# A change to a kernel

A Trainium2 kernel in raw Bass. Each change is traced through the code before it is run; then its result is given, and at the end why.

## The inputs

From the reference program:

~~~python
D_MODEL = 1024
BATCH = 1
SEQ = 256
DEPTH = 2
GRID_W = 64
CTX_LEN = 256
HEAD_DIM = 64
N_Q_HEADS = 8
N_KV_HEADS = 2
Q_PER_KV = N_Q_HEADS // N_KV_HEADS
D_ATTN = N_Q_HEADS * HEAD_DIM
D_KV = N_KV_HEADS * HEAD_DIM
WINDOW = 128
BLOCK = 128
ROPE_THETA = 10000.0
D_SSM = D_MODEL // 2
SSM_GROUP = 16
N_SSM_GROUPS = D_SSM // SSM_GROUP
SSM_STATE = 64
D_IN = D_ATTN + 2 * D_KV + D_SSM + 2 * D_MODEL
D_FF = 2816
N_EXPERTS = 8
TOP_K = 2
D_FF_EXPERT = 3584
N_DENSE = (DEPTH + 1) // 2
N_MOE = DEPTH // 2
RMS_EPS = 1e-6
NEG_INF = -1e30
kernel_name = 'hybrid_dit_window_gqa_s5_moe'
_drawn_inputs = setup_inputs
def setup_inputs(seed: int = 0) -> dict:
    key = jax.random.key(seed)
    ks = iter(jax.random.split(key, 40))
    f32 = jnp.float32
    def nrm(shape, s):
        return s * jax.random.normal(next(ks), shape, f32)
    D = D_MODEL
    G, P, H = N_SSM_GROUPS, SSM_STATE, SSM_GROUP
    n_idx = jnp.arange(P, dtype=f32)
    return {
        'x': nrm((BATCH, SEQ, D), 1.0),
        'c': nrm((BATCH, D), 1.0),
        'ctx': nrm((BATCH, CTX_LEN, D), 1.0),
        'c_ctx': nrm((D,), 1.0),
        'w_mod': nrm((DEPTH, D, 6 * D), 0.5 * D ** -0.5),
        'b_mod': nrm((DEPTH, 6 * D), 0.02),
        'norm_g': 1.0 + nrm((DEPTH, 4, D), 0.02),
        'w_in': nrm((DEPTH, D, D_IN), D ** -0.5),
        'attn_sink': nrm((DEPTH, N_Q_HEADS), 0.5),
        'ssm_a_re': -0.5 + nrm((DEPTH, 2, G, P), 0.01),
        'ssm_a_im': math.pi * n_idx + nrm((DEPTH, 2, G, P), 0.01),
        'ssm_log_dt': jax.random.uniform(next(ks), (DEPTH, 2, G), f32, math.log(1e-3), math.log(1e-1)),
        'ssm_b_re': nrm((DEPTH, 2, G, P, H), (2.0 * H) ** -0.5),
        'ssm_b_im': nrm((DEPTH, 2, G, P, H), (2.0 * H) ** -0.5),
        'ssm_c_re': nrm((DEPTH, 2, G, H, P), (2.0 * P) ** -0.5),
        'ssm_c_im': nrm((DEPTH, 2, G, H, P), (2.0 * P) ** -0.5),
        'ssm_d': nrm((DEPTH, D_SSM), 1.0),
        'w_glu': nrm((DEPTH, D_SSM, D_SSM), D_SSM ** -0.5),
        'b_glu': nrm((DEPTH, D_SSM), 0.02),
        'w_branch_attn': nrm((DEPTH, D_ATTN, D), D_ATTN ** -0.5),
        'w_branch_ssm': nrm((DEPTH, D_SSM, D), D_SSM ** -0.5),
        'w_out': nrm((DEPTH, D, D), D ** -0.5),
        'w_ffn_gate': nrm((N_DENSE, D, D_FF), D ** -0.5),
        'w_ffn_up': nrm((N_DENSE, D, D_FF), D ** -0.5),
        'w_ffn_down': nrm((N_DENSE, D_FF, D), D_FF ** -0.5),
        'w_router': nrm((N_MOE, D, N_EXPERTS), D ** -0.5),
        'b_router': nrm((N_MOE, N_EXPERTS), 0.01),
        'w_exp_gate': nrm((N_MOE, N_EXPERTS, D, D_FF_EXPERT), D ** -0.5),
        'w_exp_up': nrm((N_MOE, N_EXPERTS, D, D_FF_EXPERT), D ** -0.5),
        'w_exp_down': nrm((N_MOE, N_EXPERTS, D_FF_EXPERT, D), D_FF_EXPERT ** -0.5),
    }
def setup_inputs(seed=0):
    import zlib
    import numpy as np
    out = dict(_drawn_inputs(seed))
    spreads = {}
    factors = {'attn_sink': 8.0, 'ssm_a_re': 6.668, 'b_glu': 8.0, 'b_router': 4.232}
    for name, (base, spread) in spreads.items():
        noise = np.random.default_rng([zlib.crc32(name.encode()), seed]).standard_normal(out[name].shape)
        drawn = base * np.exp(spread * noise) if base else spread * noise
        out[name] = __import__('jax').numpy.asarray(drawn.astype(out[name].dtype))
    for name, factor in factors.items():
        out[name] = (out[name] * factor).astype(out[name].dtype)
    return out
~~~

## The kernel

This version passes the check below. Parts that the changes do not touch are left out, as marked.

~~~python
from contextlib import ExitStack
import numpy as np
import concourse.bass as bass
from concourse import mybir
F = mybir.dt.float32
R = mybir.dt.float32r
I32 = mybir.dt.int32
ACT = mybir.ActivationFunctionType
ALU = mybir.AluOpType
AX = mybir.AxisListType.X
P = 128
L = 2
D = 1024
KT = D // P
N = 512
TT = N // P
CTX = 256
# ... lines 18 to 22 left out
G = 32
H = 16
T = 8
C = N // T
DFF = 2816
DFE = 3584
NE = 8
# ... lines 30 to 38 left out
def toks(l):
    return [0, 1, 2, 3] if l == 0 else [2, 3]
class Banks:
# ... lines 42 to 45 left out
    def begin(self, pe, key, bank, i=None, per=0):
        if self.uses[bank] > 0:
            pe.wait_ge(self.free[bank], self.uses[bank] if i is None else self.uses[bank] + i * per)
        self.uses[bank] += 1
        assert key not in self.emptied, key
        self.emptied[key] = (self.free[bank], self.uses[bank], per, bank)
    def end(self, ins, key, per=0):
        bank = self.emptied[key][3]
# ... lines 54 to 56 left out
    def end_unit(self, ins, key, unit, per=0):
        ins.then_inc(self.w_used, 1)
        self.filled[key] = (self.w_used, unit + 1, per)
    def wait(self, eng, key, i=None, turns_back=0):
        sem, count, per = self.filled[key]
        count -= turns_back * per
        eng.wait_ge(sem, count if i is None else count + i * per)
    def release(self, ins, key):
        ins.then_inc(self.emptied[key][0], 1)
    def released(self, eng, key, i=None, turns_back=0):
        sem, count, per, _ = self.emptied[key]
        count -= turns_back * per
        eng.wait_ge(sem, count if i is None else count + i * per)
class Chain:
    def __init__(self, eng, sem):
        self.eng, self.sem, self.n, self.off = eng, sem, 0, None
    def __call__(self, ins):
        ins.then_inc(self.sem, 1)
        self.n += 1
        self.eng.wait_ge(self.sem, self.n if self.off is None else self.n + self.off)
# ... lines 77 to 81 left out
        for nb in range(12):
# ... lines 83 to 94 left out
        for nb in range(2):
            rows(("pa", l, nb), a["w_branch_attn"][l], 0, 4, nb * 512, 512)
            rows(("pb", l, nb), a["w_branch_ssm"][l], 0, 4, nb * 512, 512)
        for nb in range(2):
# ... lines 99 to 116 left out
EC = 512
NEC = DFE // EC
MAXB = 11
# ... lines 120 to 129 left out
def build_program(nc, a, consts, out):
    units = weight_units(a)
    U = {u[0]: n for n, u in enumerate(units)}
    NU = len(units)
    eorder = moe_order()
    EUNITS = len(eorder)
    EU = {kc: n for n, kc in enumerate(eorder)}
    ctx = ExitStack()
    with ctx:
# ... lines 139 to 143 left out
        def sb(name, shape, dt, at):
            return nc.alloc_sbuf_tensor_at(name, shape, dt, offset=at)
        r_raw, r_split = region(3 * 8192), region(3 * 16384)
        r_x, r_ht, r_ot = region(16384), region(32768), region(16384)
# ... lines 148 to 150 left out
        raw = sb("raw", [P, 3, 2048], F, r_raw)
        split = sb("split", [P, 3, 2, 2048], R, r_split)
        X = sb("X", [P, TT, D], F, r_x)
        S = sb("ssm_state", [P, 2, G, C], F, r_x)
        STR = sb("ssm_out", [P, 2, 4, N], R, r_x)
        HT = sb("HT", [P, 2, KT, N], R, r_ht)
        XC = sb("block_in", [P, 2, KT, P], R, r_ht)
        XM = sb("block_in_f", [P, KT, P], F, r_ht + 8192)
        HB = sb("block_hidden", [P, 2, 2, 4, P], R, r_ht + 12288)
        YE = sb("block_out", [P, D], F, r_ht + 20480)
        SB = sb("block_silu", [P, 2, EC], F, r_ht + 24576)
        HE = sb("block_hidden_f", [P, 2, EC], F, r_ht + 28672)
        BM = sb("b_mod_rows", [2, L, 6 * D], F, r_ht)
# ... lines 164 to 169 stand in the diff
        GB = sb("gate_rows", [P, 2, D], F, r_gb)
        UC = sb("chunked_u", [P, G, C], F, r_gb)
        qT = sb("qT", [P, TT, 4, P], F, r_qk)
        kT = sb("kT", [P, N], F, r_qk + 8192)
        V = sb("V", [P, TT, P], F, r_qk + 10240)
        QS = sb("q_tok", [P, TT, 512], F, r_qs)
# ... lines 176 to 191 left out
        PUT = sb("put", [P, 2, P], F, r_qk + 3584)
        SLOT = sb("slot_of", [P, 2, MAXB + 1], F, r_qk + 4608)
        GB_ = sb("gate_of", [P, 2, MAXB + 1], F, r_qk + 4704)
        SEL = sb("selected", [P, 2, NE], F, r_qk + 4800)
# ... lines 196 to 202 stand in the diff
        SIL = sb("silu", [P, 2, 512], F, r_uy)
        HF = sb("hidden_f", [P, 2, 512], F, r_uy + 4096)
        PW = sb("powers", [P, 2, T + 1, G], F, r_small)
        BB = sb("b_bar", [P, 2, G, H], F, r_small + 2304)
        CC = sb("c_mat", [P, 2, G, H], F, r_small + 2304 + 4096)
        A8 = sb("a_chunk", [P, 2, 2, G], F, r_small + 2304 + 8192)
        PG = sb("powers_in_out", [P, 2, 2, T, G], F, r_small + 11008)
        BT = sb("b_bar_tmp", [P, 2, 512], F, r_small + 11008)
# ... lines 211 to 214 left out
        TM = sb("tmp", [P, 512], F, r_ring + 8192)
        CW = sb("cond_cols", [P, 2, KT, P], R, r_ring)
        STG = sb("stage", [P, 2, 512], F, r_ring)
        JUNK = sb("junk", [P, 2, D], F, r_ring)
        TN = sb("norm_tmp", [P, 2, 512], F, r_ring + 4096)
# ... lines 220 to 230 left out
        CT = small("consts", [P, 768 + 128])
        EYE = CT[:, 0:128]
# ... lines 233 to 241 left out
        SS = small("sumsq", [P, TT])
        RS = small("rstd", [P, TT])
# ... lines 244 to 248 left out
        RT = small("recur_tmp", [P, 2, 2, G])
# ... lines 250 to 256 left out
        BR = small("router_bias", [P, NE])
# ... lines 258 to 260 left out
        modrow = nc.dram_tensor("mod_rows", [L, 2, 6 * D], F).ap()
# ... lines 262 to 268 stand in the diff
        free = [sem(f"bank_free{i}") for i in range(8)]
        w_landed = [sem(f"w_landed{i}") for i in range(3)]
        w_round, w_split, w_used = sem("w_rounded"), sem("w_split"), sem("w_used")
        banks = Banks(full, free, w_used)
        dve_step, act_step, pool_step = sem("dve_step"), sem("act_step"), sem("pool_step")
# ... lines 274 to 276 left out
        ld_cols, ld_x, ld_gb, cols_ready = sem("ld_cols"), sem("ld_x"), sem("ld_gb"), sem("cols_ready")
        sq_done, ms_ready, rt_done = sem("sq_done"), sem("ms_ready"), sem("rt_done")
        xn_ready, ht_hi, ht_ready = sem("xn_ready"), sem("ht_hi"), sem("ht_ready")
# ... lines 280 to 292 left out
        y_zero, x_new, x_stored = sem("y_zero"), sem("x_new"), sem("x_stored")
# ... lines 294 to 301 left out
        ht_ready_at = {(0, 0): 8, (0, 1): 16, (1, 0): 24, (1, 1): 32}
        att_items = lambda l: [(t, h) for t in toks(l) for h in range(NH)]
# ... lines 304 to 311 stand in the diff
        block = ctx.enter_context(nc.Block())
        def unit_view(slot, part, nk, ncol):
            return split[:, slot, part, :].rearrange("p (a n) -> p a n", a=nk)
        @block.tensor
        def _(pe):
            def unit(key):
                n = U[key]
                pe.wait_ge(w_split, n + 1)
                nk = units[n][2]
# ... lines 321 to 325 left out
            def bank(i):
                return banks_t[i]
# ... lines 328 to 346 left out
            def columns(l):
                pe.wait_ge(ld_cols, 96 * (l + 1))
                banks.begin(pe, ("cols", l), 7)
                banks.end(nc.tensor.transpose(bank(7)[:, 0:100], CR[:, :], EYE[0:100, 0:100]), ("cols", l))
            def norm(l, n, tiles):
                pe.wait_ge(xn_ready, xn_ready_at[(l, n)])
                for k in range(KT):
                    key = ("norm", l, n, k)
# ... lines 355 to 361 stand in the diff
                for i, ukey in enumerate(keys):
                    w = unit(ukey)
                    nk = units[U[ukey]][2]
                    for t in tiles:
# ... lines 366 to 368 left out
                        for k in range(nk):
                            kk = i * nk + k
# ... lines 371 to 378 left out
            def inproj(l):
                pe.wait_ge(ht_ready, ht_ready_at[(l, 0)])
# ... lines 381 to 609 left out
            def ffn():
                base = U[("g", 0)]
# ... lines 612 to 639 left out
            def gather(name, i=None):
                pe.wait_ge(pick_ready, 1 if i is None else i + 2)
                for half in range(2):
                    b = 3 - half
                    banks.begin(pe, (name, half), b, i, MOE_USES[b])
# ... lines 645 to 651 stand in the diff
                for nb in range(2):
                    banks.released(pe, ("ye0", nb), done)
# ... lines 654 to 660 left out
            def block_turn(i):
                def eunit(kch):
                    n = NU + EU[kch]
                    pe.wait_ge(w_split, n + 1 + i * EUNITS)
                    nk = 2 if kch[0] == "d" else 4
# ... lines 666 to 684 left out
                def down(c):
                    banks.released(pe, ("he", c), i)
                    for h in range(2):
# ... lines 688 to 691 left out
                        last = (c, h) == (NEC - 1, 1)
# ... lines 693 to 722 left out
            def router():
# ... lines 724 to 735 left out
                o = bank(1)[:, 0:3 * NE].rearrange("p (t e) -> p t e", t=3)
# ... lines 737 to 739 left out
                nc.tensor.matmul(o[:, 2, :], ONES[:, :], SEL[:, 0, :], start=True, stop=False)
                ins = nc.tensor.matmul(o[:, 2, :], ONES[:, :], SEL[:, 1, :], start=False, stop=True)
# ... lines 742 to 748 stand in the diff
            for l in range(L):
                ssm_prep(l)
                columns(l)
                norm(l, 0, range(4))
# ... lines 753 to 760 left out
                if l == 0:
                    pe.wait_ge(ht_ready, ht_ready_at[(l, 1)])
                    ffn()
                else:
                    router()
                    pe.wait_ge(plan_ready, 1)
                    blocks = pe.value_load(PLANI[0:1, 0:1], min_val=NE, max_val=MAXB)
                    with pe.Fori(0, blocks) as i:
                        block_turn(i)
                    scatter("back_last", blocks - 1, blocks)
        @block.scalar
        def _(act):
# ... lines 773 to 779 stand in the diff
                    slot = full_u % 3
                    if i is None:
                        act.wait_ge(w_landed[slot], 16 * (u // 3 + 1))
                        if u >= 3:
                            act.wait_ge(w_used, u - 2)
                    else:
                        act.wait_ge(w_landed[slot], 16 * (full_u // 3 + 1) + i * (16 * EUNITS // 3))
                        act.wait_ge(w_used, full_u - 2 + i * EUNITS)
                    nc.scalar.activation(split[:, slot, 0, :], raw[:, slot, :], ACT.Copy).then_inc(w_round, 1)
                    rounded[0] += 1
# ... lines 790 to 796 left out
            def norm(l, n, tiles):
# ... lines 798 to 802 left out
                a0, a1 = tiles[0], tiles[-1] + 1
                nc.scalar.activation(RS[:, a0:a1], RS[:, a0:a1], ACT.Sqrt).then_inc(rt_done, 1)
            def norm_hi(l, n, c0):
                for k in range(KT):
                    banks.released(act, ("norm", l, n, k))
# ... lines 808 to 814 stand in the diff
                nc.scalar.activation(RS[:, a0:a1], RS[:, a0:a1], ACT.Sqrt).then_inc(rt_done, 1)
            def store_x(l, n):
                tiles = toks(l)
                act.wait_ge(x_new, x_new_at[(l, n)])
                if (l, n) == (1, 1):
# ... lines 820 to 828 stand in the diff
                nc.scalar.activation(ZS[:, 7, :], ZS[:, 6, :], ACT.Sin)
                nc.scalar.activation(ZS[:, 8, :], ZS[:, 6, :], ACT.Sin, scale=0.5).then_inc(sin_done, 1)
                act.wait_ge(ld_x, ld_x_at[(l, 0)])
                norm(l, 0, list(range(4)))
                norm_hi(l, 0, 0)
                round_to(U[("kv", l)] + 2)
# ... lines 835 to 854 left out
                for q in range(4):
                    banks.wait(act, ("uc", l, q))
                    banks.release(nc.scalar.activation(UC[:, 8 * q:8 * q + 8, :].rearrange("p a b -> p (a b)"),
                                                       banks_t[6 + q % 2][:, :], ACT.Copy), ("uc", l, q))
                for q in range(8):
                    for r in range(2):
                        banks.wait(act, ("gt", l, q, r))
# ... lines 862 to 867 stand in the diff
                for i in range(8):
                    round_to(U[("gate", l, i)] + 2)
                    for f in range(2):
                        banks.wait(act, ("gate", l, i, f))
# ... lines 872 to 945 left out
                act.dma_start(YK[:, c0 // P:TT, :], yscr[l, c0:N, :].rearrange("(t p) n -> p t n", p=P)).then_inc(ld_y, 16)
# ... lines 947 to 963 left out
                for nb in range(2):
                    round_to(U[("pb", l, nb)] + 2)
                    for f in range(4):
                        k = 8 * l + 4 * nb + f
                        act.wait_ge(m_f, k + 1)
                        nc.scalar.activation(HT[:, 0, 4 * nb + f, c0:N], MT1[:, f, c0:N], ACT.Copy).then_inc(m_hi, 1)
# ... lines 970 to 983 left out
                def ffn():
                    base = U[("g", 0)]
# ... lines 986 to 1009 left out
                def hidden_hi(c, i):
                    banks.wait(act, ("he", c), i)
                    if c >= 2:
                        banks_used = NU + EU[("d", c - 2, 1)] + 1
                        act.wait_ge(w_used, banks_used + i * EUNITS)
                    elif c == 1:
                        act.wait_ge(w_used, NU + EU[("d", NEC - 2, 1)] + 1 - EUNITS + i * EUNITS)
                    else:
                        act.wait_ge(w_used, NU + i * EUNITS)
# ... lines 1019 to 1025 stand in the diff
                        banks.wait(act, ("ge", c), i)
                        if c >= 2:
                            banks.released(act, ("ue", c - 2), i)
                        banks.release(nc.scalar.activation(SB[:, c % 2, :], banks_t[4 + c % 2][:, :], ACT.Silu), ("ge", c))
                        if c == 2:
                            banks.wait(act, "put", i)
                            banks.release(nc.scalar.activation(PUT[:, :, :].rearrange("p a b -> p (a b)"),
                                                               banks_t[2][:, 0:2 * P], ACT.Copy), "put")
                        if c > 0:
                            hidden_hi(c - 1, i)
                        round_to(EU[("u", c, 1)] + 2, i)
# ... lines 1037 to 1054 stand in the diff
                square_sums(l, "r1", YA, toks(l))
                store_x(l, 1)
        @block.vector
        def _(dve):
            chain = Chain(dve, dve_step)
# ... lines 1060 to 1066 stand in the diff
                    slot = full_u % 3
                    dve.wait_ge(w_round, full_u + 1 if i is None else full_u + 1 + i * EUNITS)
                    V_.tensor_tensor(split[:, slot, 1, :], raw[:, slot, :], split[:, slot, 0, :].bitcast(F),
                                     ALU.subtract).then_inc(w_split, 1)
                    split_n[0] += 1
            def lo(out_, src, hi, sem=None):
                ins = V_.tensor_tensor(out_, src, hi.bitcast(F), ALU.subtract)
                return ins.then_inc(sem, 1) if sem is not None else ins
# ... lines 1075 to 1116 left out
            def ssm_prep(l):
# ... lines 1118 to 1155 left out
                t0, t1 = (BT[:, r, :].rearrange("p (g h) -> p g h", g=G) for r in range(2))
# ... lines 1157 to 1171 left out
                V_.tensor_copy(A8[:, 1, 1, :], PW[:, 1, 8, :]).then_inc(prep_done, 1)
# ... lines 1173 to 1181 left out
            def rstd(l, n, tiles):
                k = norm_no[(l, n)]
                a0, a1 = tiles[0], tiles[-1] + 1
                dve.wait_ge(sq_done, k + 1)
                V_.tensor_scalar(RS[:, a0:a1], SS[:, a0:a1], 1.0 / D, EPS, ALU.mult, ALU.add).then_inc(ms_ready, 1)
                dve.wait_ge(rt_done, k + 1)
# ... lines 1188 to 1197 stand in the diff
                    banks.wait(dve, key)
                    kk = ht_ready_at[(l, n)] - 8 + k
                    if kk >= 2 and (l, n) != (1, 1):
                        dve.wait_ge(ht_ready, kk - 1)
                    dst = (lambda s: HTF[:, k, :]) if (l, n) == (1, 1) else (lambda s: TN[:, k % 2, s * CTX:(s + 1) * CTX])
                    for s in sorted({t // 2 for t in tiles}):
                        c = s * 32 + 16 * n + k
# ... lines 1205 to 1216 stand in the diff
                shape = dst(0).shape
                bc = lambda z: z.unsqueeze(1).unsqueeze(1).broadcast_to(list(shape))
                t0 = TM[:, 0:nh * 32].rearrange("p (a b c) -> p a b c", b=shape[2], c=32)
                t1 = TM[:, 256:256 + nh * 32].rearrange("p (a b c) -> p a b c", b=shape[2], c=32)
                chain(V_.tensor_tensor(dst(0), src(0), bc(c), ALU.mult))
                chain(V_.tensor_tensor(t0, src(1), bc(s), ALU.mult))
# ... lines 1223 to 1227 left out
                V_.tensor_tensor(dst(1), dst(1), t1, ALU.add).then_inc(done, 1)
# ... lines 1229 to 1284 left out
            def v_back(l, q):
# ... lines 1286 to 1296 stand in the diff
                def maxes(i):
                    t, h = items[i]
                    w = N if t >= 2 else CTX
# ... lines 1300 to 1325 left out
            def ssm_out(l):
                dve.wait_ge(ld_skip, 16 * (l + 1))
                chain(V_.tensor_tensor(DR[:, :, :], DR[:, :, :], EYE[0:H, 0:H].unsqueeze(1).broadcast_to([H, G, H]), ALU.mult))
                for q in range(9):
                    if q < 8:
# ... lines 1331 to 1333 left out
                        else:
                            banks.wait(dve, ("gate", l, 7, 1))
# ... lines 1336 to 1385 left out
            def merge_b(l, nb, f, c0):
# ... lines 1387 to 1393 left out
                lo(HT[:, 1, 4 * nb + f, c0:N], MT1[:, f, c0:N], HT[:, 0, 4 * nb + f, c0:N], m_ready)
            def residual(l, n):
                rstd(l, f"r{n}", toks(l))
# ... lines 1397 to 1405 stand in the diff
                for n, (kind, c) in enumerate(ffn_order(DFF // FC)):
                    split_to(base + n + 2)
                    if kind == "u":
# ... lines 1409 to 1431 left out
            def picks(dst, j, sem, gates=None):
                iota = TAB[:, 1, :]
                for t in range(2):
                    slot = SLOT[:, t, bass.ds(j, 1)]
# ... lines 1436 to 1440 left out
            def block_in(name, i=None):
                for half in range(2):
                    banks.wait(dve, (name, half), i)
                    for k in range(4):
                        kk = 4 * half + k
                        c = 32 + 16 + kk
                        ins = V_.tensor_scalar(XM[:, kk, :], banks_t[3 - half][:, k * P:(k + 1) * P],
                                               AF[:, 1, 1, kk:kk + 1], COLS[:, c:c + 1], ALU.mult, ALU.add)
                    banks.release(ins, (name, half))
                banks.released(dve, (name, 1), i)
                dve.wait_ge(xc_hi, 1 if i is None else i + 2)
                lo(XC[:, 1, :, :], XM[:, :, :], XC[:, 0, :, :], xc_ready)
            def add_block(name, i):
# ... lines 1454 to 1460 stand in the diff
                banks.wait(dve, ("he", c), i)
                dve.wait_ge(he_hi, c + 1 + i * NEC)
                banks.release(lo(HB[:, c % 2, 1, :, :].rearrange("p a b -> p (a b)"), banks_t[2 + c % 2][:, :],
                                 HB[:, c % 2, 0, :, :].rearrange("p a b -> p (a b)")), ("he", c))
            def block_turn(i):
                for c in range(NEC):
# ... lines 1467 to 1479 left out
                    banks.release(V_.tensor_tensor(HE[:, c % 2, :], banks_t[6 + c % 2][:, :], SB[:, c % 2, :], ALU.mult),
                                  ("ue", c))
# ... lines 1482 to 1488 stand in the diff
                banks.release(V_.tensor_tensor(LG[:, :, :], banks_t[0][:, 0:2 * NE].rearrange("p (t e) -> p t e", t=2),
                                               BR[:, :].unsqueeze(1).broadcast_to([P, 2, NE]), ALU.add), "router")
# ... lines 1491 to 1524 left out
            def plan():
# ... lines 1526 to 1553 left out
                V_.tensor_copy(PLANI[:, :], PLAN[:, :]).then_inc(plan_ready, 1)
            for l in range(L):
# ... lines 1556 to 1568 left out
                if l == 0:
                    ffn()
                    for t in range(TT):
                        for nb in range(2):
                            banks.released(dve, ("fd", DFF // FC - 1, t, nb))
# ... lines 1574 to 1588 stand in the diff
                        for nb in range(2):
                            banks.released(dve, ("back_last", t, nb), blocks - 1)
# ... lines 1591 to 1593 left out
        def _(pool):
# ... lines 1595 to 1600 left out
            def ssm_loads(l):
                if l > 0:
                    pool.wait_ge(x_new, x_new_at[(0, 1)])
# ... lines 1604 to 1612 left out
            for l in range(L):
                for d in range(2):
                    if l > 0 and d == 0:
                        pool.wait_ge(x_new, x_new_at[(0, 1)])
# ... lines 1617 to 1619 left out
                if l == 0:
                    pool.dma_start(X[:, 0:2, :], a["ctx"][0].rearrange("(t p) d -> p t d", p=P)).then_inc(ld_x, 16)
                    pool.dma_start(X[:, 2:4, :], a["x"][0].rearrange("(t p) d -> p t d", p=P)).then_inc(ld_x, 16)
# ... lines 1623 to 1631 left out
                    for x in range(2):
                        pool.wait_ge(mod_stored[x], 16 * 6 * L)
# ... lines 1634 to 1647 left out
                for s in range(2):
                    h = slice(64 * s, 64 * s + 64)
                    nc.gpsimd.tensor_copy(UP[h, :, :, :].rearrange("p g t h -> p t g h"),
                                          UU[h, :, :].rearrange("p t (g h) -> p t g h", g=H)).then_inc(u_grouped, 1)
# ... lines 1652 to 1686 stand in the diff
                    pool.wait_ge(g_stored[x], 128 * (l + 1))
                c0 = 0 if l == 0 else CTX
                for ft in range(8):
                    if ft >= 2:
                        pool.wait_ge(m_f, 8 * l + ft - 1)
                    elif ft == 0:
                        banks.released(pool, ("o", l, 3))
                    pool.dma_start(SGA[:, ft % 2, c0:N], gscr[l, ft, :, c0:N]).then_inc(ld_g[ft % 2], 16)
                    pool.dma_start(SGB[:, ft % 2, c0:N], gscr[l, 8 + ft, :, c0:N]).then_inc(ld_g[ft % 2], 16)
                for n_ in range(2):
# ... lines 1697 to 1717 stand in the diff
            def load_to(n):
                while loaded[0] <= min(n, NU - 1):
                    u = loaded[0]
                    if u >= 3:
                        sp.wait_ge(w_split, u - 2)
                    _, src, nk, ncol = units[u]
                    sp.dma_start(raw[:, u % 3, :].rearrange("p (a n) -> p a n", a=nk), src).then_inc(w_landed[u % 3], 16)
                    loaded[0] += 1
            for l in range(L):
                load_to(U[("glu", l)] + 2)
                for q in range(8):
# ... lines 1729 to 1731 left out
                    if q >= 2:
                        banks.wait(sp, ("y", l, q - 2))
                    for t in range(T):
                        sp.dma_start(MI[t * H:(t + 1) * H, x, :, :],
                                     KB[:, x, :, 7 - t:15 - t, :].rearrange("p g t h -> p g (t h)")).then_inc(mi_loaded[x], 16)
            sp.dma_start(WR[:, :, :], a["w_router"][0].rearrange("(k p) e -> p k e", p=P)).then_inc(ld_wr, 16)
            sp.dma_start(BR[:, :], a["b_router"][0].partition_broadcast(P)).then_inc(ld_wr, 16)
# ... lines 1739 to 1758 stand in the diff
    masks = [np.where(np.abs(q + P * t - k) <= 128, f(0), f(NEG)) for t in range(2)]
    rows, width = 256 // 64, 64
# ... lines 1761 to 1765 left out
    before = (np.arange(P)[:, None] < np.arange(P)[None, :]).astype(f)
# ... lines 1767 to 1790 left out
~~~

## The check

Each version is built for the chip and then run in the instruction-level simulator with its race detector on. The run must end, and the outputs must be finite and agree with the reference within bounds. A version can fail by a data race, a semaphore race, a deadlock, NaN or inf, wrong values, a read of memory that it has not written, or a refusal by the build. The simulator fills memory that was never written with NaN and refuses most reads of bytes that still belong to an earlier tile.

## Change 1, to the kernel above

~~~diff
--- before.py
+++ after.py
@@ -164,6 +164,7 @@
         Hm = sb("read_mats", [P, 2, 2, 4, P], F, r_ht)
         KB = sb("lag_blocks", [H, 2, 4, 15, H], F, r_ht + 8192)
         MI = sb("chunk_mats", [P, 2, 4, P], F, r_ht + 8192 + 7680)
+        REV = sb("reversal", [P, 2, G, 16], F, r_ht + 8192 + 7680 + 4096)
         GTR = sb("glu_in", [P, 2, 4, N], R, r_ht)
         OT = sb("attn_out", [P, 2, 4, N], R, r_ot)
         YA = sb("YA", [P, TT, D], F, r_ot)
@@ -196,7 +197,6 @@
         OV = sb("overflow", [P, 4, NE], F, r_qk + 4864)
         PLAN = sb("plan_f", [P, 16], F, r_qk + 4992)
         PLANI = sb("plan", [P, 16], I32, r_qk + 5056)
-        XR = sb("x_residual", [P, 2, D], F, r_ot)
         MS = sb("mod_stage", [2, 2, 512], F, r_qk + 16384)
         UP = sb("u_grouped", [P, H, T, H], F, r_ot)
         HTF = sb("HT_f32", [P, KT, CTX], F, r_uy)
@@ -262,7 +262,7 @@
         uscr = nc.dram_tensor("u_scratch", [L, N, DS], F).ap()
         yscr = nc.dram_tensor("y_scratch", [L, N, DS], F).ap()
         gscr = nc.dram_tensor("gate_scratch", [L, 16, P, N], F).ap()
-        xscr = nc.dram_tensor("x_scratch", [2 * L - 1, N, D], F).ap()
+        xscr = nc.dram_tensor("x_scratch", [N, D], F).ap()
         def sem(name):
             return ctx.enter_context(nc.semaphore(name))
         full = [sem(f"bank_full{i}") for i in range(8)]
@@ -304,8 +304,7 @@
         att_base = [0, 4 * NH]
         norm_no = {(0, 0): 0, (0, "r0"): 1, (0, 1): 2, (0, "r1"): 3, (1, 0): 4, (1, "r0"): 5, (1, 1): 6, (1, "r1"): 7}
         x_new_at = {(0, 0): 4, (0, 1): 8, (1, 0): 10, (1, 1): 12}
-        x_stores_before = {(0, 1): 1, (1, 0): 2, (1, 1): 3}
-        ld_x_at = {(0, 0): 32, (0, 1): 64, (0, 2): 80, (1, 0): 80, (1, 1): 96, (1, 2): 112}
+        ld_x_at = {(0, 0): 32, (0, 1): 64, (0, 2): 64, (1, 0): 64, (1, 1): 80, (1, 2): 80}
         ld_sink, ya_done = sem("ld_sink"), sem("ya_done")
         pool_n = [0]
         ffn_hc0 = [0, 2 * (DFF // FC)]
@@ -355,7 +354,7 @@
                     b = 6 + k % 2
                     banks.begin(pe, key, b)
                     for t in tiles:
-                        ins = nc.tensor.transpose(bank(b)[:, t * P:(t + 1) * P], X[:, t, k * P:(k + 1) * P], EYE)
+                        ins = nc.tensor.transpose(bank(b)[:, t * P:(t + 1) * P], YA[:, t, k * P:(k + 1) * P], EYE)
                     banks.end(ins, key)
             def tok_major(name, l, tiles, keys, width, src):
                 n = len(keys)
@@ -645,7 +644,7 @@
                     for k in range(4):
                         for t in range(2):
                             kk = 4 * half + k
-                            ins = nc.tensor.matmul(bank(b)[:, k * P:(k + 1) * P], X[:, 2 + t, kk * P:(kk + 1) * P],
+                            ins = nc.tensor.matmul(bank(b)[:, k * P:(k + 1) * P], YA[:, 2 + t, kk * P:(kk + 1) * P],
                                                    PICK[:, t, :], start=t == 0, stop=t == 1)
                     banks.end(ins, (name, half), 0 if i is None else MOE_FULLS[b])
             def scatter(name, i, done):
@@ -742,7 +741,7 @@
                 banks.end(ins, "rank")
                 for nb in (1, 0):
                     banks.begin(pe, ("ye0", nb), nb, None, MOE_USES[nb])
-                    ins = nc.tensor.matmul(bank(nb)[:, :], PUT[:, 0, :], X[:, 2, nb * 512:(nb + 1) * 512],
+                    ins = nc.tensor.matmul(bank(nb)[:, :], PUT[:, 0, :], YA[:, 2, nb * 512:(nb + 1) * 512],
                                            start=True, stop=True)
                 banks.end(ins, ("ye0", 0), MOE_FULLS[0])
                 gather("ga0")
@@ -773,7 +772,7 @@
             chain = Chain(act, act_step)
             rounded = [0]
             def round_to(n, i=None, base=0):
-                last = NU if i is None else EUNITS
+                last = NU + 3 if i is None else EUNITS + 3
                 while rounded[0] <= min(n, last - 1):
                     u = rounded[0]
                     full_u = u if i is None else NU + u
@@ -808,7 +807,8 @@
                     nc.scalar.activation(HT[:, 0, k, c0:N], TN[:, k % 2, c0:N], ACT.Copy).then_inc(ht_hi, 1)
             def square_sums(l, n, src, tiles):
                 for t in tiles:
-                    chain(nc.scalar.activation(JUNK[:, t % 2, :], src[:, t, :], ACT.Square, accum_out=SS[:, t:t + 1]))
+                    y = src[:, t - 2 if (l, n) == (1, "r1") else t, :]
+                    chain(nc.scalar.activation(JUNK[:, t % 2, :], y, ACT.Square, accum_out=SS[:, t:t + 1]))
                 nc.scalar.nop().then_inc(sq_done, 1)
                 act.wait_ge(ms_ready, norm_no[(l, n)] + 1)
                 a0, a1 = tiles[0], tiles[-1] + 1
@@ -820,9 +820,8 @@
                     for t in (2, 3):
                         act.dma_start(out[0, (t - 2) * P:(t - 1) * P, :], X[:, t, :]).then_inc(out_stored, 16)
                     act.wait_ge(out_stored, 32)
-                else:
-                    act.dma_start(xscr[2 * l + n, tiles[0] * P:N, :].rearrange("(t p) d -> p t d", p=P),
-                                  X[:, tiles[0]:TT, :]).then_inc(x_stored, 16)
+                elif (l, n) == (0, 1):
+                    act.dma_start(xscr.rearrange("(t p) d -> p t d", p=P), X[:, :, :]).then_inc(x_stored, 16)
             for l in range(L):
                 c0 = 0 if l == 0 else CTX
                 act.wait_ge(ang_ready, l + 1)
@@ -862,6 +861,8 @@
                         banks.release(nc.scalar.activation(GT[:, r, :, :].rearrange("p a b -> p (a b)"),
                                                            banks_t[4 + r][:, :], ACT.Copy), ("gt", l, q, r))
                     banks.wait(act, ("v", l, q))
+                    if l > 0 and q == 0:
+                        act.wait_ge(x_stored, 16)
                     nc.scalar.activation(S[0:64, :, 4 * q:4 * q + 4, 1:C],
                                          banks_t[q % 2][0:64, :].rearrange("p (r g c) -> p r g c", r=2, g=4)[:, :, :, 0:C - 1],
                                          ACT.Copy).then_inc(v_fwd, 1)
@@ -1019,7 +1020,6 @@
                     nc.scalar.activation(HB[:, c % 2, 0, :, :].rearrange("p a b -> p (a b)"), banks_t[2 + c % 2][:, :],
                                          ACT.Copy).then_inc(he_hi, 1)
                 def block_turn(i):
-                    round_to(2, i)
                     block_out(i)
                     for c in range(NEC):
                         round_to(EU[("g", c, 1)] + 2, i)
@@ -1037,18 +1037,20 @@
                         if c > 0:
                             round_to(EU[("d", c - 1, 1)] + 2, i)
                     hidden_hi(NEC - 1, i)
+                    round_to(EUNITS, i)
                     block_in("ga", i)
+                    round_to(EUNITS + 2, i)
                 if l == 0:
                     ffn()
                 else:
                     act.wait_ge(top_diff, 1)
                     nc.scalar.activation(RW[:, :, 2:3], RW[:, :, 1:2], ACT.Exp).then_inc(top_exp, 1)
-                    round_to(NU - 1)
                     block_in("ga0")
+                    round_to(NU + 2)
                     act.wait_ge(plan_ready, 1)
                     blocks = act.value_load(PLANI[0:1, 0:1], min_val=NE, max_val=MAXB)
                     with act.Fori(0, blocks) as i:
-                        rounded[0] = 0
+                        rounded[0] = 3
                         block_turn(i)
                     block_out(blocks)
                 act.wait_ge(ya_done, l + 1)
@@ -1060,7 +1062,7 @@
             V_ = nc.vector
             split_n = [0]
             def split_to(n, i=None):
-                last = NU if i is None else EUNITS
+                last = NU + 3 if i is None else EUNITS + 3
                 while split_n[0] <= min(n, last - 1):
                     u = split_n[0]
                     full_u = u if i is None else NU + u
@@ -1188,10 +1190,8 @@
                 chain(V_.reciprocal(RS[:, a0:a1], RS[:, a0:a1]))
             def norm(l, n, tiles):
                 rstd(l, n, tiles)
-                if (l, n) != (0, 0):
-                    dve.wait_ge(x_stored, 16 * x_stores_before[(l, n)])
                 for t in tiles:
-                    V_.tensor_scalar(X[:, t, :], X[:, t, :], RS[:, t:t + 1], None, ALU.mult).then_inc(xn_ready, 1)
+                    V_.tensor_scalar(YA[:, t, :], X[:, t, :], RS[:, t:t + 1], None, ALU.mult).then_inc(xn_ready, 1)
                 for k in range(KT):
                     key = ("norm", l, n, k)
                     b = banks_t[6 + k % 2]
@@ -1205,12 +1205,14 @@
                         ins = V_.tensor_scalar(dst(s), b[:, s * CTX:(s + 1) * CTX], AF[:, s, n, k:k + 1],
                                                COLS[:, c:c + 1], ALU.mult, ALU.add)
                     banks.release(ins, key)
-                    if (l, n) == (1, 1):
-                        continue
-                    banks.released(dve, key)
-                    dve.wait_ge(ht_hi, kk + 1)
-                    a0 = tiles[0] * P
-                    lo(HT[:, 1, k, a0:N], TN[:, k % 2, a0:N], HT[:, 0, k, a0:N], ht_ready)
+                    if (l, n) != (1, 1) and k > 0:
+                        norm_lo(l, n, k - 1, tiles[0] * P)
+                if (l, n) != (1, 1):
+                    norm_lo(l, n, KT - 1, tiles[0] * P)
+            def norm_lo(l, n, k, a0):
+                banks.released(dve, ("norm", l, n, k))
+                dve.wait_ge(ht_hi, ht_ready_at[(l, n)] - 8 + k + 1)
+                lo(HT[:, 1, k, a0:N], TN[:, k % 2, a0:N], HT[:, 0, k, a0:N], ht_ready)
             def rope(src, dst, nh, t, key, done):
                 c = COS[:, t - 2, :]
                 s = SIN[:, t - 2, :]
@@ -1286,11 +1288,12 @@
                 key = ("v", l, q)
                 banks.wait(dve, key)
                 dve.wait_ge(v_fwd, 8 * l + q + 1)
+                if l > 0 and q == 0:
+                    dve.wait_ge(x_stored, 16)
                 v = banks_t[q % 2][64:P, :].rearrange("p (r g c) -> p r g c", r=2, g=4)
                 s = S[64:P, :, 4 * q:4 * q + 4, :]
-                chain(V_.tensor_copy(s[:, :, :, 0:31], v[:, :, :, 1:32]))
-                chain(V_.tensor_copy(s[:, :, :, 32:63], v[:, :, :, 33:64]))
-                banks.release(V_.tensor_copy(s[:, :, :, 63:64], v[:, :, :, 0:1]), key)
+                chain(V_.tensor_copy(s[:, :, :, 1:33], v[:, :, :, 31::-1]))
+                banks.release(V_.tensor_copy(s[:, :, :, 33:64], v[:, :, :, 63:32:-1]), key)
             def attention(l):
                 items = att_items(l)
                 dve.wait_ge(ld_sink, 16 * (l + 1))
@@ -1397,9 +1400,9 @@
                 dve.wait_ge(ld_gb, 32 * (2 * l + n + 1))
                 dve.wait_ge(ld_x, ld_x_at[(l, n + 1)])
                 for t in toks(l):
-                    chain(V_.scalar_tensor_tensor(YA[:, t, :], YA[:, t, :], RS[:, t:t + 1], GB[:, t // 2, :], ALU.mult, ALU.mult))
-                    old = XR[:, t - 2, :] if (l, n) == (1, 1) else X[:, t, :]
-                    V_.tensor_tensor(X[:, t, :], old, YA[:, t, :], ALU.add).then_inc(x_new, 1)
+                    y = YA[:, t - 2 if (l, n) == (1, 1) else t, :]
+                    chain(V_.scalar_tensor_tensor(y, y, RS[:, t:t + 1], GB[:, t // 2, :], ALU.mult, ALU.mult))
+                    V_.tensor_tensor(X[:, t, :], X[:, t, :], y, ALU.add).then_inc(x_new, 1)
                 dve.wait_ge(x_new, x_new_at[(l, n)])
             def ffn():
                 base = U[("g", 0)]
@@ -1454,7 +1457,7 @@
                 for t in range(2):
                     for nb in range(2):
                         banks.wait(dve, (name, t, nb), i)
-                        y = YA[:, 2 + t, nb * 512:(nb + 1) * 512]
+                        y = YA[:, t, nb * 512:(nb + 1) * 512]
                         b = banks_t[(5, 7, 2, 3)[2 * t + nb]][:, :]
                         banks.release(V_.tensor_tensor(y, y, b, ALU.add), (name, t, nb))
             def hidden_lo(c, i):
@@ -1482,7 +1485,9 @@
                     if c > 0:
                         split_to(EU[("d", c - 1, 1)] + 2, i)
                 hidden_lo(NEC - 1, i)
+                split_to(EUNITS, i)
                 block_in("ga", i)
+                split_to(EUNITS + 2, i)
             def router():
                 banks.wait(dve, "router")
                 dve.wait_ge(ld_wr, 32)
@@ -1574,15 +1579,16 @@
                 else:
                     chain(V_.memset(PUT[:, :, :], 0.0))
                     chain(V_.memset(ONES[:, :], 1.0))
-                    chain(V_.memset(YA[:, 2:4, :], 0.0))
+                    chain(V_.memset(YA[:, 0:2, :], 0.0))
                     router()
                     dve.wait_ge(ld_tab, 16)
                     picks(PICK, 0, pick_ready)
                     block_in("ga0")
+                    split_to(NU + 2)
                     dve.wait_ge(plan_ready, 1)
                     blocks = dve.value_load(PLANI[0:1, 0:1], min_val=NE, max_val=MAXB)
                     with dve.Fori(0, blocks) as i:
-                        split_n[0] = 0
+                        split_n[0] = 3
                         block_turn(i)
                     add_block("back_last", blocks - 1)
                     for t in range(2):
@@ -1652,35 +1658,33 @@
                 banks.released(pool, ("kT", l))
                 pool.dma_start(DR[:, :, :].rearrange("p g h -> p (g h)"), a["ssm_d"][l].partition_broadcast(H))\
                     .then_inc(ld_skip, 16)
+                if l > 0:
+                    pool.wait_ge(x_stored, 16)
                 for q in range(8):
                     banks.released(pool, ("v", l, q))
                 base = pool_n[0]
-                nc.gpsimd.memset(S[0:64, :, :, 0:1], 0.0).then_inc(pool_step, 1)
-                nc.gpsimd.memset(S[64:P, :, :, 31:32], 0.0).then_inc(pool_step, 1)
-                pool.wait_ge(pool_step, base + 2)
-                n = base + 2
-                fwd = [(i, i + 1) for i in range(1, 63)]
-                bwd = [(c, c - 1) for c in range(30, 0, -1)] + [(0, 63)] + [(c, c - 1) for c in range(63, 32, -1)]
-                for pair in zip(fwd, bwd):
-                    sides = [(slice(0, 64), pair[0]), (slice(64, P), pair[1])]
-                    for stage in range(4):
-                        for h, (p0, p1) in sides:
-                            s = S[h, :, :, p0]
-                            d = S[h, :, :, p1]
-                            m0, m1 = RT[h, 0, :, :], RT[h, 1, :, :]
-                            if n > base + 2:
-                                pool.wait_ge(pool_step, n - 1)
-                            if stage == 0:
-                                ins = nc.gpsimd.tensor_tensor(m0, A8[h, 0, :, :], s, ALU.mult)
-                            elif stage == 1:
-                                ins = nc.gpsimd.tensor_tensor(m1, A8[h, 1, :, :], s[:, ::-1, :], ALU.mult)
-                            elif stage == 2:
-                                ins = nc.gpsimd.tensor_tensor(m0, m0, m1, ALU.add)
-                            else:
-                                ins = nc.gpsimd.tensor_tensor(d, d, m0, ALU.add)
-                            ins.then_inc(pool_step, 1)
-                            n += 1
+                nc.gpsimd.memset(S[:, :, :, 0:1], 0.0).then_inc(pool_step, 1)
+                n = base + 1
+                for c in range(1, C - 1):
+                    state, nxt = S[:, :, :, c], S[:, :, :, c + 1]
+                    m0, m1 = RT[:, 0, :, :], RT[:, 1, :, :]
+                    pool.wait_ge(pool_step, n)
+                    nc.gpsimd.tensor_tensor(m0, A8[:, 0, :, :], state, ALU.mult).then_inc(pool_step, 1)
+                    nc.gpsimd.tensor_tensor(m1, A8[:, 1, :, :], state[:, ::-1, :], ALU.mult).then_inc(pool_step, 1)
+                    pool.wait_ge(pool_step, n + 2)
+                    nc.gpsimd.tensor_tensor(m0, m0, m1, ALU.add).then_inc(pool_step, 1)
+                    pool.wait_ge(pool_step, n + 3)
+                    nc.gpsimd.tensor_tensor(nxt, nxt, m0, ALU.add).then_inc(pool_step, 1)
+                    n += 4
                 pool.wait_ge(pool_step, n)
+                banks.wait(pool, ("gate", l, 7, 1))
+                for half in range(l, 2):
+                    low = S[64:P, :, :, 32 * half:32 * half + 16]
+                    high = S[64:P, :, :, 32 * half + 16:32 * half + 32]
+                    for dst, src in ((REV[64:P], low), (low, high[:, :, :, ::-1]), (high, REV[64:P][:, :, :, ::-1])):
+                        nc.gpsimd.tensor_copy(dst, src).then_inc(pool_step, 1)
+                        n += 1
+                        pool.wait_ge(pool_step, n)
                 pool_n[0] = n
                 pool.nop().then_inc(rec_done, 1)
                 for x in range(2):
@@ -1697,21 +1701,17 @@
                     if n_ == 0:
                         pool.wait_ge(m_ready, 8 * (l + 1))
                     else:
-                        if l == 0:
-                            pool.wait_ge(ht_ready, ht_ready_at[(l, 1)])
-                        pool.wait_ge(x_stored, 16 * (2 * l + 1))
+                        pool.wait_ge(x_new, x_new_at[(l, 0)])
                     for s in range(2):
                         pool.dma_start(GB[:, s, :], modrow[l, s, (3 * n_ + 2) * D:(3 * n_ + 3) * D].partition_broadcast(P))\
                             .then_inc(ld_gb, 16)
                     if (l, n_) == (0, 0):
                         pool.dma_start(X[:, 0:2, :], a["ctx"][0].rearrange("(t p) d -> p t d", p=P)).then_inc(ld_x, 16)
                         pool.dma_start(X[:, 2:4, :], a["x"][0].rearrange("(t p) d -> p t d", p=P)).then_inc(ld_x, 16)
+                    elif (l, n_) == (1, 0):
+                        pool.dma_start(X[:, 2:4, :], xscr[CTX:N, :].rearrange("(t p) d -> p t d", p=P)).then_inc(ld_x, 16)
                     elif (l, n_) == (1, 1):
-                        pool.dma_start(XR[:, :, :], xscr[2, CTX:N, :].rearrange("(t p) d -> p t d", p=P)).then_inc(ld_x, 16)
                         pool.dma_start(TAB[:, :, :], consts[:, 896:1152].rearrange("p (a b) -> p a b", a=2)).then_inc(ld_tab, 16)
-                    else:
-                        t0 = toks(l)[0]
-                        pool.dma_start(X[:, t0:TT, :], xscr[2 * l + n_ - 1, t0 * P:N, :].rearrange("(t p) d -> p t d", p=P)).then_inc(ld_x, 16)
         @block.sync
         def _(sp):
             loaded = [0]
@@ -1739,20 +1739,26 @@
             load_to(NU - 1)
             sp.wait_ge(plan_ready, 1)
             blocks = sp.value_load(PLANI[0:1, 0:1], min_val=NE, max_val=MAXB)
+            def load_unit(n, expert, i):
+                kind, c, h = eorder[n]
+                slot = (NU + n) % 3
+                sp.wait_ge(w_split, NU + n - 2 + i * EUNITS)
+                w = a[{"g": "w_exp_gate", "u": "w_exp_up", "d": "w_exp_down"}[kind]][0][bass.ds(expert, 1)]
+                w = w.rearrange("e k n -> (e k) n")
+                if kind == "d":
+                    src = w[c * EC + h * 256:c * EC + (h + 1) * 256, :]
+                else:
+                    src = w[h * 512:(h + 1) * 512, c * EC:(c + 1) * EC]
+                nk = 2 if kind == "d" else 4
+                sp.dma_start(raw[:, slot, :].rearrange("p (a n) -> p a n", a=nk),
+                             src.rearrange("(a p) n -> p a n", p=P)).then_inc(w_landed[slot], 16)
             with sp.Fori(0, blocks) as i:
                 expert = sp.value_load(PLANI[0:1, bass.ds(i + 1, 1)], min_val=0, max_val=NE - 1)
-                for n, (kind, c, h) in enumerate(eorder):
-                    slot = (NU + n) % 3
-                    sp.wait_ge(w_split, NU + n - 2 + i * EUNITS)
-                    w = a[{"g": "w_exp_gate", "u": "w_exp_up", "d": "w_exp_down"}[kind]][0][bass.ds(expert, 1)]
-                    w = w.rearrange("e k n -> (e k) n")
-                    if kind == "d":
-                        src = w[c * EC + h * 256:c * EC + (h + 1) * 256, :]
-                    else:
-                        src = w[h * 512:(h + 1) * 512, c * EC:(c + 1) * EC]
-                    nk = 2 if kind == "d" else 4
-                    sp.dma_start(raw[:, slot, :].rearrange("p (a n) -> p a n", a=nk),
-                                 src.rearrange("(a p) n -> p a n", p=P)).then_inc(w_landed[slot], 16)
+                for n in range(EUNITS):
+                    load_unit(n, expert, i)
+            expert = sp.value_load(PLANI[0:1, 1:2], min_val=0, max_val=NE - 1)
+            for n in range(3):
+                load_unit(n, expert, blocks)
 def constants():
     f = np.float32
     q, k = np.arange(P)[:, None], np.arange(CTX)[None, :]
~~~

### Trace

1. Inventory in diff order.
- `REV` is added at r_ht+19968. `XR` goes. `xscr` becomes one [N, D] copy. `ld_x_at` is renumbered and `x_stores_before` goes.
- PE transposes, gathers and the zero "ye0" product read `YA` in place of `X`.
- ACT: the `round_to` limit becomes NU+3 / EUNITS+3. `square_sums` uses tile t-2 for (1,"r1"). There is one x store, at (0,1), and an `x_stored` wait before `S`. Expert units are prefetched.
- DVE: `split_to` changes likewise. `norm` writes `YA`, and `norm_lo` runs one k late. `v_back` reverses. `residual` works in place on `X`. The MoE sum moves to `YA[:, 0:2]`, and the loop starts at 3.
- Pool: one 128-partition recurrence, then a half reversal through `REV`. Waits and loads are reduced.
- SP: `load_unit`, plus three extra units after the loop.

2. `REV` space. The shape 2·32·16·4 gives 4096 bytes, so it spans r_ht+19968 to 24064, inside 32768. `Hm` takes 8192, `KB` 7680 and `MI` 4096, ending exactly at 19968. `GTR` ends at 16384. `HT[:, 1]` does cover these bytes. Can a gate matmul still be reading them? `banks.wait(pool, ("gate", l, 7, 1))` stands before the first copy. The later `HT[:, 1, ...]` writes in `merge_b` follow the SSM output, which needs `rec_done`.

3. `v_back` values. The old backward order visits 31, 30..0, 63..32, with s[31]=0, s[30]=v[31], s[0]=v[1], s[63]=v[0], s[62]=v[63], s[32]=v[33]. The new order index j has s[0]=0, s[1:33]=v[31..0] (32 elements) and s[33:64]=v[63..33] (31 elements). The counts match. Old position c is new index 31-c in the low half and 95-c in the high half, so each half must be reversed.

4. Reversal. `REV`=low, low=reverse(high), high=reverse(REV) over 16+16 columns gives c→31-c inside each half. Each copy is followed by `pool.wait_ge(pool_step, n)`. For l=1 only half 1 is turned. Columns 0:32 are the context, and layer 1 takes `yscr[l, c0:N]` with c0=256, that is chunks 32 to 63. The unturned half is finite. Negative steps were already used (`s[:, ::-1, :]`), and the patterns have three free dims.

5. Recurrence counts. The memset makes base+1. At c=1 the wait is base+1, two products give base+3, the wait n+2 = base+3, one add, the wait n+3 = base+4, the last add gives base+5, and n becomes base+5. At c=62 the writes reach column 63. Full waits stand between dependent Pool instructions. The `m0` overwrite at the next c waits for all four. `rec_done` on a nop follows a wait for n.

6. `S` over `X` in layer 1. The store DMA reads `X` after `x_new` 8. ACT, DVE and Pool each wait `x_stored` 16 before their first `S` write. Pool's reload from `xscr` comes later in its own stream, so the store has landed. Layer 0 has no store before `S`, and reloads ctx and x from the inputs.

7. `ld_x`: 32 at first, 64 after the second pair, 80 after the (1,0) reload. `residual(0,0)` waits 64, `residual(0,1)` 64, `residual(1,0)` 80 and `residual(1,1)` 80. All are reachable. ACT at l=1 waits 64, but its own `store_x(0,1)` has waited `x_new` 8, so the squares read the new `X`.

8. `YA` as the norm output. Before (0,1) and (1,0), `residual` ends with a wait on `x_new`, so its reads of `YA` are complete. `OT` and `UP` share r_ot. They are written from projections, which need `HT`, which needs every transpose of `YA`. For (1,1), tiles 2 and 3 keep the normalised rows for the gathers, while `memset(YA[:, 0:2, :])` and `add_block` use tiles 0 and 1. `square_sums` and `residual` use t-2. `PUT` is zero and `YA[:, 2]` finite for "ye0". Buffers in lines 176 to 191 may also lie at r_ot; those lines are not printed.

9. The late `norm_lo`. `TN[:, k % 2]` at k=2 of (0,0): kk=2, the wait is `ht_ready` 1, and lo(0) was issued after affine 1. At k=7 the wait is 6, and lo(5) was issued after affine 6. At (0,1) k=0, kk=8 and the wait is 7, already met. ACT's read of the slot precedes lo through `ht_hi`. The last lo comes after the loop. For (1,1) neither call runs. There is no cycle.

10. Pool's `GB` load for n_=1 now waits only `x_new_at[(l, 0)]`. The removed `ht_ready` and `x_stored` waits protected the reload of `X`, which is gone. `GB`'s old readers are the residual, finished at that count. `TAB` is loaded after the same residual, whose end the old store wait also implied.

11. Prefetch before the loop. SP enters its loop after `plan_ready`. Unit NU waits `w_split` NU-2, and NU+2 waits NU. ACT rounds NU+2 after `w_used` NU, with every static unit used. DVE follows through `w_round`. No `plan()` call is printed between `router()` and the wait on `plan_ready`, so DVE must issue it inside `router()`, before `split_to(NU + 2)`.

12. Inside the loop EUNITS = 7·6 = 42, divisible by 3. Local unit 42 waits `w_landed` at 14 more loads per slot, the count of the next turn's first load. SP loads it after `w_split` NU-2+42(i+1), that is after local unit 39 is split. ACT's wait is `w_used` NU+40+42i, and PE reaches it without the next gather. Units 43 and 44 are taken after `block_in`. The next turn starts at 3. On the last turn SP supplies three units from `PLANI[0:1, 1:2]`, a valid expert. Nothing starves.

13. The higher static limit. Does an earlier call now run past NU-1? `round_to(U[("pb", 1, nb)] + 2)` is followed by units of w_out: 1024·1024 elements in slots of 128·2048 make four units, so it stays below NU. The rounding calls for w_out itself lie in left-out lines. If one of them asked for the last unit plus two in layer 1, ACT would wait for unit NU, which SP loads only after `plan_ready`, and that would be a hang. The printed lines do not show such a call, so this stays open.

14. Final `X`. `X[:, 2:4]` keeps the (1,0) result, since the norm no longer overwrites it, and this region held the gather source throughout MoE before. `X + y` is therefore the right sum, and `out` reads it after `x_new` 12.

15. Weighing. The printed chains close. The riskiest new access is `REV` inside `HT`, closed by the wait on ("gate", l, 7, 1). The remaining doubt is a lookahead over NU-1 in unprinted lines, which would be a deadlock. The forecast is a pass, with that reservation.

Verdict before the run: it passes the check (chance of passing: 68 in 100).

### Result

The version deadlocked.

~~~text
DeadlockException: Deadlock detected!
simulate(): machine quiescent with 9 timeline(s) still parked — deadlock:
  Core 0: SP waits for DVE, DVE waits for ACT, ACT waits for SP.
  The program has branches, so an instruction said to be still to come may never run.
  Core 0: SP is stuck at I-14821 (TensorLoad, kernel.py:1741): plan_ready (Sem192) is 0 and must be >= 1. DVE I-12883 (TensorCopy, kernel.py:1559) would add 1, but comes 120 instructions after I-12648, where DVE is stuck.
  Core 0: DVE is stuck at I-12648 (TensorTensor, kernel.py:1071): w_rounded (Sem119) is 125 and must be >= 126. ACT I-9273 (Activation, kernel.py:787) would add 1, but comes 1 instruction after I-9272, where ACT is stuck; 44 more instructions would add to it.
  Core 0: ACT is stuck at I-9272 (EventSemaphore, just before kernel.py:787): w_landed2 (Sem118) is 656 and must be >= 672. SP I-14858 (DMACopy, kernel.py:1753) would add 16, but comes 11 instructions after I-14821, where SP is stuck; 14 more instructions would add to it.
  Core 0: PE is stuck at I-6758 (EventSemaphore, just before kernel.py:357): xn_ready (Sem141) is 12 and must be >= 14. DVE I-12670 (TensorScalarPtr, kernel.py:1194) would add 1, but comes 12 instructions after I-12648, where DVE is stuck; 1 more instruction would add to it.
  Core 0: PL is stuck at I-14393 (DMACopy, kernel.py:1706): x_n
~~~

## Trying a fix

Step 13 found it: with NU at 125, a lookahead, likely in left-out lines, makes ACT wait for `w_landed2` 672, unit 125, and DVE for `w_rounded` 126. Only the explicit prefetch calls need limit NU+3; `round_to` and `split_to` must otherwise stop at NU.

~~~diff
--- before.py
+++ after.py
@@ -772,6 +772,6 @@
             chain = Chain(act, act_step)
             rounded = [0]
-            def round_to(n, i=None, base=0):
-                last = NU + 3 if i is None else EUNITS + 3
+            def round_to(n, i=None, base=0, ahead=0):
+                last = NU + ahead if i is None else EUNITS + 3
                 while rounded[0] <= min(n, last - 1):
                     u = rounded[0]
@@ -1047,5 +1047,5 @@
                     nc.scalar.activation(RW[:, :, 2:3], RW[:, :, 1:2], ACT.Exp).then_inc(top_exp, 1)
                     block_in("ga0")
-                    round_to(NU + 2)
+                    round_to(NU + 2, ahead=3)
                     act.wait_ge(plan_ready, 1)
                     blocks = act.value_load(PLANI[0:1, 0:1], min_val=NE, max_val=MAXB)
@@ -1062,6 +1062,6 @@
             V_ = nc.vector
             split_n = [0]
-            def split_to(n, i=None):
-                last = NU + 3 if i is None else EUNITS + 3
+            def split_to(n, i=None, ahead=0):
+                last = NU + ahead if i is None else EUNITS + 3
                 while split_n[0] <= min(n, last - 1):
                     u = split_n[0]
@@ -1585,5 +1585,5 @@
                     picks(PICK, 0, pick_ready)
                     block_in("ga0")
-                    split_to(NU + 2)
+                    split_to(NU + 2, ahead=3)
                     dve.wait_ge(plan_ready, 1)
                     blocks = dve.value_load(PLANI[0:1, 0:1], min_val=NE, max_val=MAXB)
~~~

Ordinary static calls stop at unit 124, so DVE reaches norm (1,1), the router and `plan_ready`. SP then enters its loop and supplies units 125 to 127 to the two calls with `ahead=3`, and both counters start the loop at 3 as intended. No semaphore count changes. The stalled run never reached the expert loop, so a fault in its prefetch or in the final use of `YA` could still show; the counts traced there close, so a pass is likely. Chance of passing: 83 in 100.

The patched version passed the check.

By the patched code the ordinary static calls end at unit 124. The run confirms that the expert loop, with its three extra units, completes with correct outputs; the patched version was not run on a chip. The patch cures the fault and gives up no part of the prefetch. `round_to` and `split_to` were mended together, so neither mend is proven alone. That the overrunning calls stand in left-out lines was marked as likely.

## Why change 1 failed

The rule comes from the code and the message: each engine meets its waits in program order, so no engine may wait for a load that depends on its own later work. SP issues unit NU only after `plan_ready`, and DVE gives that only after the norm (1,1). Before the change, `min(n, last - 1)` with `last = NU` cut the static lookahead short. A chip would hang too, since the cycle lies in the kernel's own semaphores.

The trace in hindsight. Step 13 reached the right place and named the exact hang, then left it open: "The printed lines do not show such a call". Step 15 turned that into a pass with a reservation. The printed code spoke against that. The old body held `min(n, last - 1)` with `last = NU`, a clamp that matters to a static call only if it asks beyond NU-1. The printed static stages look ahead by 2, as in `round_to(U[("pb", l, nb)] + 2)` and `split_to(base + n + 2)`. The same habit in the w_out stage of layer 1, likely the last static units, passes NU-1 before the norm (1,1) and the plan.

Step 12's "Nothing starves" holds for the expert loop and its prologue, which the patched version keeps. It did not cover the static calls. Step 11's order, with the plan issued before the split to NU+2, agrees with the pass of the patched version.

To carry over. When a change raises the clamp of a shared lookahead helper, check every existing caller near the old limit: a call that was silently cut short may now wait for a load that is issued only after that engine's own later work.
